# A change to a kernel

A Trainium2 kernel in raw Bass. Each change is traced through the code before it is run; then its result is given, and at the end why.

## The inputs

From the reference program:

~~~python
D_MODEL = 1024
BATCH = 1
SEQ = 128
DEPTH = 2
DEC_BATCH = 1
DEC_SEQ = 512
PAST_LEN = 128
GRID_W = 64
HEAD_DIM = 64
N_HEADS = 8
N_KV_HEADS = 2
ATTN_WIDTH = N_HEADS * HEAD_DIM
KV_WIDTH = N_KV_HEADS * HEAD_DIM
POOL_WIDTH = D_MODEL - ATTN_WIDTH
POOL_WINDOWS = (2, 4, 8, 16)
N_POOL_GROUPS = 4
POOL_GROUP_DIM = POOL_WIDTH // N_POOL_GROUPS
IN_WIDTH = ATTN_WIDTH + 2 * KV_WIDTH + POOL_WIDTH
D_FF = 2816
CONV_WIDTH = 3
Q_BLOCK = 128
ROPE_THETA = 10000.0
EPS = 1e-6
N_MOD = 6
kernel_name = 'hybrid_attn_pool_diffusion_trunk'
_drawn_inputs = setup_inputs
def setup_inputs(seed: int = 0) -> dict:
    key = jax.random.key(seed)
    ks = jax.random.split(key, 24)
    nrm = jax.random.normal
    f32 = jnp.float32
    d = D_MODEL
    return {
        'x_prompt': nrm(ks[0], (BATCH, SEQ, d), f32),
        'x_sample': nrm(ks[1], (DEC_BATCH, DEC_SEQ, d), f32),
        'cache_k': nrm(ks[2], (DEC_BATCH, DEPTH, PAST_LEN, N_KV_HEADS, HEAD_DIM), f32),
        'cache_v': nrm(ks[3], (DEC_BATCH, DEPTH, PAST_LEN, N_KV_HEADS, HEAD_DIM), f32),
        'c': nrm(ks[4], (DEC_BATCH, d), f32),
        'c_ctx': nrm(ks[5], (d,), f32),
        'w_mod': nrm(ks[6], (DEPTH, d, N_MOD * d), f32) * (0.5 * d ** -0.5),
        'b_mod': nrm(ks[7], (DEPTH, N_MOD * d), f32) * 0.01,
        'norm1_g': 1.0 + 0.05 * nrm(ks[8], (DEPTH, d), f32),
        'w_in': nrm(ks[9], (DEPTH, d, IN_WIDTH), f32) * d ** -0.5,
        'q_norm_g': 1.0 + 0.05 * nrm(ks[10], (DEPTH, HEAD_DIM), f32),
        'k_norm_g': 1.0 + 0.05 * nrm(ks[11], (DEPTH, HEAD_DIM), f32),
        'w_pool': nrm(ks[12], (DEPTH, N_POOL_GROUPS, POOL_GROUP_DIM, POOL_GROUP_DIM), f32) * POOL_GROUP_DIM ** -0.5,
        'pool_scale': 1.0 + 0.05 * nrm(ks[13], (DEPTH, POOL_WIDTH), f32),
        'w_out': nrm(ks[14], (DEPTH, d, d), f32) * d ** -0.5,
        'norm2_g': 1.0 + 0.05 * nrm(ks[15], (DEPTH, d), f32),
        'w_up': nrm(ks[16], (DEPTH, d, 2 * D_FF), f32) * d ** -0.5,
        'conv_w': nrm(ks[17], (DEPTH, CONV_WIDTH, 2 * D_FF), f32) * CONV_WIDTH ** -0.5,
        'conv_b': nrm(ks[18], (DEPTH, 2 * D_FF), f32) * 0.01,
        'w_down': nrm(ks[19], (DEPTH, D_FF, d), f32) * D_FF ** -0.5,
        'final_norm_g': 1.0 + 0.05 * nrm(ks[20], (d,), f32),
    }
def setup_inputs(seed=0):
    import zlib
    import numpy as np
    out = dict(_drawn_inputs(seed))
    spreads = {}
    factors = {'cache_k': 8.0,
     'cache_v': 6.665,
     'b_mod': 3.696,
     'q_norm_g': 8.0,
     'pool_scale': 3.926,
     'conv_b': 8.0}
    for name, (base, spread) in spreads.items():
        noise = np.random.default_rng([zlib.crc32(name.encode()), seed]).standard_normal(out[name].shape)
        drawn = base * np.exp(spread * noise) if base else spread * noise
        out[name] = __import__('jax').numpy.asarray(drawn.astype(out[name].dtype))
    for name, factor in factors.items():
        out[name] = (out[name] * factor).astype(out[name].dtype)
    return out
~~~

## The kernel

This version passes the check below. Parts that the changes do not touch are left out, as marked.

~~~python
from contextlib import ExitStack
import numpy as np
import concourse.bass as bass
from concourse import mybir
F32 = mybir.dt.float32
F32R = mybir.dt.float32r
ALU = mybir.AluOpType
ACT = mybir.ActivationFunctionType
AX_X = mybir.AxisListType.X
P = 128
HALF = P // 2
QUAD = 32
# ... lines 13 to 19 left out
def shape_constants(n_prompt, n_sample, head_dim):
    ident = np.eye(P, dtype=np.float32)
# ... lines 22 to 37 left out
    fold = np.tile(np.eye(QUAD), (P // QUAD, P // QUAD))
# ... lines 39 to 41 left out
def build(nc, x_prompt, x_sample, cache_k, cache_v, c, c_ctx, w_mod, b_mod, norm1_g, w_in,
          q_norm_g, k_norm_g, w_pool, pool_scale, w_out, norm2_g, w_up, conv_w, conv_b,
          w_down, final_norm_g, consts, y_prompt, y_sample, new_k, new_v):
    DEPTH, D, IN_WIDTH = w_in.shape
    TP, TS = x_prompt.shape[1], x_sample.shape[1]
    T = TP + TS
    PAST = cache_k.shape[2]
    HD = cache_k.shape[4]
    KV = cache_k.shape[3] * HD
    NPOOL = w_pool.shape[1]
    AW = D - NPOOL * P
# ... lines 53 to 55 left out
    NK = D // P
    NT = T // P
    NQ = AW // P
    NF = FF // P
    NG = 2
    FG = NF // NG
# ... lines 62 to 66 left out
    HALVES = ((0, EDGE), (EDGE, T))
    A_LO, A_HI = EDGE, T
    A_TILES, B_TILES = range(EDGE // P, NT), range(EDGE // P)
    SEG_A, SEG_B = ((1, EDGE, T),), ((0, 0, TP), (1, TP, EDGE))
    N_IN, N_OUT = IN_WIDTH // P, NK
    PER_GROUP = 2 * FG + NK
    PER_LAYER = N_IN + N_OUT + NG * PER_GROUP
    IN_U, IN_K, IN_V, IN_Q = 0, NPOOL, NPOOL + 1, NPOOL + 2
    IN_COLUMN = [AW + 2 * KV + P * g for g in range(NPOOL)] + [AW, AW + KV] + [P * t for t in range(NQ)]
    NE = 1 + NQ
    E_TILE = [IN_K] + [IN_Q + t for t in range(NQ)]
    def tile_in(L):
        return L * PER_LAYER
# ... lines 80 to 88 left out
        at = 0 if b == 1 else NH // 2
        UNITS += [(b, h) for h in range(at)] + [(0, 2 * (b - 1) + i) for i in range(2)] + [(b, h) for h in range(at, NH)]
    NU = len(UNITS)
    GROUPS = []
# ... lines 93 to 96 left out
    GROUP_END = {end: i for i, (end, _, _) in enumerate(GROUPS)}
    with ExitStack() as ctx:
        def sb(name, shape, dt=F32, at=ctx):
            return at.enter_context(nc.sbuf_tensor(name, shape, dt))
        def sem(name):
            return ctx.enter_context(nc.semaphore(name))
        x = sb("x", [P, NK, T])
        w_raw = sb("w_raw", [P, 2, FG, P])
        w_hi = sb("w_hi", [P, 2, FG, P], F32R)
        w_lo = sb("w_lo", [P, 2, FG, P], F32R)
        mod_raw = sb("mod_raw", [P, 2, D])
# ... lines 108 to 123 stand in the diff
        k_out = sb("k_out", [P, P])
        sq = sb("sq", [P, 2, T])
        ssum = sb("ssum", [P, T])
        v_feat = sb("v_feat", [P, T])
        prob = [sq[:, 0, :], sq[:, 1, :], v_feat[:, :]]
# ... lines 129 to 132 left out
        first_rows = mod_acc[:, 1, :].rearrange("p (s c) -> p s c", s=2)
        first_gain = sb("first_gain", [P, NK])
        first_sum = sb("first_sum", [P, 2, 4, 2])
# ... lines 136 to 142 stand in the diff
            with ExitStack() as own:
                xin = sb("xin", [P, NT, D], at=own)
                rows = sb("rows", [P, DEPTH, 3, P], at=own)
                cond_rows = sb("cond_rows", [2 * NK, P], at=own)
                N_FIRST = 3
                w_first = sb("w_first", [P, N_FIRST, 2, NK, 2 * P], at=own)
                xhat = xin[:, :, :].rearrange("p b d -> p (b d)").rearrange("p (k t) -> p k t", k=NK)
            with ExitStack() as own:
                norm_t = sb("norm_t", [P, 2, T], at=own)
            with ExitStack() as own:
# ... lines 153 to 160 left out
                w_third_in = [t[:, :, :].rearrange("p g t -> p (g t)")[:, 0:NK * P].rearrange("p (k n) -> p k n", k=NK)
# ... lines 162 to 177 left out
        pair = [ctx.enter_context(nc.psum_tensor(f"pair{i}", [P, 2 * 512], F32)) for i in range(4)]
        LIN0 = 512 - EDGE
        lin = [pair[i][:, LIN0:LIN0 + T] for i in range(4)]
# ... lines 181 to 184 left out
        N_ROWS = (114, 88, 52)
        assert 2 * NF == 44 and NK == 8
        def v(L, place, i, n=1):
            return vec[:, L, place[0], ds(place[1] + i, n)]
        s_const, s_rows, s_x = sem("const_loaded"), sem("rows_loaded"), [sem(f"x_loaded{b}") for b in range(5)]
        s_crow = sem("cond_rows_loaded")
        s_vec_t, s_vec = sem("vec_transposed"), sem("vec_ready")
        s_cond, s_eps = sem("cond_ready"), sem("eps_ready")
        s_xt, s_xe, s_xe_dve = sem("x_transposed"), sem("x_evacuated"), sem("x_evacuated_by_vector")
# ... lines 194 to 200 stand in the diff
        s_gain, s_mfirst = sem("gain_ready"), sem("first_used")
        s_xsq = sem("x_squares_summed")
# ... lines 203 to 208 left out
        s_stat, s_sd, s_rstd, s_bc = sem("stat_done"), sem("std_ready"), sem("rstd_ready"), sem("rstd_spread")
        s_nt, s_hhi, s_h = sem("normed"), sem("h_hi_ready"), sem("h_ready")
# ... lines 211 to 237 left out
        w_in_v = [w_in[L].rearrange("(k p) n -> p k n", p=P) for L in range(DEPTH)]
# ... lines 239 to 246 left out
        def o_place(G):
            _, b, pairs = GROUPS[G]
# ... lines 249 to 269 left out
        def up_result(g, j, s):
            return lin[2 + s if g == 0 and isinstance(j, int) and j == 1 else s]
        def e_of(n):
            return E_TILE.index(n) if n in E_TILE else None
# ... lines 274 to 281 stand in the diff
            return L * (1 + NG) * NK
        def upd_down(L, g):
            return upd_out(L) + (1 + g) * NK
        @block.sync
        def _(sp):
            def load_w(n, s, src, nk):
                if not isinstance(n, int) or n >= 2:
                    sp.wait_ge(s_wlo, n - 1)
                sp.dma_start(w_raw[:, s, 0:nk, :], src).then_inc(s_raw[s], 16)
            def load_mod(C, k, s):
                if C is None:
                    return
                if not isinstance(k, int) or unit(C, k) >= 2:
                    sp.wait_ge(s_macc, 2 * k + (2 * unit(C, 0) - 2))
                L, ch = C // N_MOD, C % N_MOD
                sp.dma_start(mod_raw[:, s, :], w_mod[L, ds(k * P, P), ch * D:(ch + 1) * D]).then_inc(s_mraw[s], 16)
            def load_first(f):
                if f >= N_FIRST:
                    sp.wait_ge(s_mfirst, f - N_FIRST + 1)
                for h in range(2):
                    for ch in range(2):
                        src = w_mod[0][h * D // 2:(h + 1) * D // 2, ch * D + f * 2 * P:ch * D + (f + 1) * 2 * P]
                        sp.dma_start(w_first[:, f % N_FIRST, ch, h * NK // 2:(h + 1) * NK // 2, :],
                                     src.rearrange("(i p) n -> p i n", p=P)).then_inc(s_first[2 * f + h], 16)
# ... lines 306 to 311 stand in the diff
                    sp.wait_ge(s_second, k - 1)
                sp.dma_start(second_place[k % 2], w_mod[0, k * P:(k + 1) * P, 2 * D:4 * D]).then_inc(s_sld[k % 2], 16)
            def load_in(L, n):
                load_w(tile_in(L) + n, n % 2, w_in_v[L][:, :, IN_COLUMN[n]:IN_COLUMN[n] + P], NK)
            def load_out(L, m):
                load_w(tile_out(L) + m, m % 2, w_out_v[L][:, :, m * P:(m + 1) * P], NK)
            for i, src in enumerate((c_ctx, c.rearrange("a d -> (a d)"))):
                sp.dma_start(cond_rows[i * NK:(i + 1) * NK, :], src.rearrange("(r c) -> r c", c=P)).then_inc(s_crow, 16)
            sp.dma_start(ident, consts[:, 0:P]).then_inc(s_const0, 16)
            sp.dma_start(fold, consts[:, n_const - P:n_const]).then_inc(s_const0, 16)
            for b in range(NT):
                src = x_prompt[0] if b == 0 else x_sample[0, (b - 1) * P:b * P, :]
                sp.dma_start(xin[:, b, :], src).then_inc(s_x[b], 16)
# ... lines 325 to 337 stand in the diff
                sp.dma_start(past[:, 0, :], cache_k[0, L].rearrange("t h d -> t (h d)")).then_inc(s_past, 16)
                sp.dma_start(past[:, 1, :], cache_v[0, L].rearrange("t h d -> t (h d)")).then_inc(s_past, 16)
                sp.dma_start(wp[:, :, :], w_pool[L].rearrange("g c d -> c g d")).then_inc(s_wp, 16)
                for n in range(N_IN):
                    if L == 0 and 2 <= n < NK:
                        load_second(n)
                    if n + 4 < N_IN:
                        load_in(L, n + 4)
                    else:
                        load_out(L, n + 4 - N_IN)
                if L == 0:
                    sp.wait_ge(s_second, NK)
# ... lines 350 to 401 left out
            for i, b in enumerate(Y_VECTOR):
                sp.wait_ge(s_yn, i + 1)
                dst = y_prompt[0] if b == 0 else y_sample[0, (b - 1) * P:b * P, :]
# ... lines 405 to 407 left out
        def _(pool):
# ... lines 409 to 423 left out
            def sq_slot(m):
                return sq[:, m % 2, :]
            def add_halves(i):
                pool.wait_ge(s_ss, adds(i - 1) + NK - 2)
                pool.wait_ge(s_sqa, 2 * i - 1)
                pool.tensor_tensor(ssum[:, A_LO:A_HI], ssum[:, A_LO:A_HI], sq[:, 0, A_LO:A_HI], ALU.add).then_inc(s_ssa, 1)
                for m in range(NK - 2, NK if i % 2 == 1 else NK - 1):
                    pool.wait_ge(s_ss, adds(i - 1) + m)
# ... lines 432 to 437 stand in the diff
                else:
                    pool.wait_ge(s_mfirst, NK // 2)
                    pool.wait_ge(s_sd, 1)
                    pool.wait_ge(s_xt, NK)
                    pool.wait_ge(s_vec, DEPTH)
                for at in (0, U_P + TP, U_S + TS):
                    pool.memset(u[:, :, at:at + PAD], 0.0).then_inc(s_upad, 1)
# ... lines 445 to 451 stand in the diff
                    for r in range(g + 1):
                        left, right = (1, 0) if r == 0 else (2 ** (r - 1), 2 ** (r - 1))
                        lo, hi = lo + left, hi - right
                        dst = tree[:, r % 2, :]
                        if r == 0 and L * NPOOL + g > 0:
                            pool.wait_ge(s_pooled, L * NPOOL + g)
                        if r > 0:
                            pool.wait_ge(s_tstep, done)
                        pool.tensor_tensor(dst[:, lo:hi], src[:, lo - left:hi - left], src[:, lo + right:hi + right],
                                           ALU.add).then_inc(s_tstep, 1)
                        done += 1
                        src = dst
                    pool.wait_ge(s_tstep, done)
                    for s, (at, n) in enumerate(((U_P, TP), (U_S, TS))):
                        for e_, a0 in enumerate((at, at + n - PAD)):
                            pool.tensor_tensor(src[:, a0:a0 + PAD], src[:, a0:a0 + PAD], edge[:, g, s, e_, :],
                                               ALU.mult).then_inc(s_tree, 1)
                for e in range(NE):
                    E = L * NE + e
# ... lines 471 to 476 stand in the diff
                    pool.wait_ge(s_rp, 2 * E + 2)
                    pool.tensor_tensor(tgt, tgt, rope[:, 1, :], ALU.add).then_inc(s_qk, 1)
                    if e == Q_POOL:
                        pool.wait_ge(s_qk, E + 1)
                        for i in range(2):
# ... lines 482 to 485 left out
                            pool.tensor_tensor(q_st[o:o + HALF, 2 * (e - 1) + i, :], qk[a:a + HALF, e % 3, :],
                                               q_st[a:a + HALF, 2 * (e - 1) + i, :].bitcast(F32),
                                               ALU.subtract).then_inc(s_qp, 1)
# ... lines 489 to 493 left out
                for g in range(NG):
                    def gate(j, L=L, g=g):
# ... lines 496 to 498 left out
                        pool.tensor_tensor(silu_a[:, :], silu_a[:, :], conv[:, 1, :], ALU.mult).then_inc(s_act, 1)
# ... lines 500 to 502 left out
                        pool.tensor_tensor(act_lo[:, j, :], silu_a[:, :], act_hi[:, j, :].bitcast(F32),
                                           ALU.subtract).then_inc(s_alo, 1)
# ... lines 505 to 511 left out
        def _(act_e):
            def hi(n, s, nk):
                act_e.wait_ge(s_raw[s], 16 * slot_loads(n, s))
                if not isinstance(n, int) or n >= 2:
# ... lines 516 to 528 stand in the diff
                act_e.wait_ge(s_xupd, upd)
                if m >= 2:
# ... lines 531 to 533 left out
                act_e.activation(sq[:, m % 2, :], x[:, m, :], ACT.Square).then_inc(s_sq, 1)
            def squares_a(i, m):
                act_e.wait_ge(s_xa, 2 * (i - 1) + m - (NK - 3))
                act_e.wait_ge(s_ss, adds(i - 1) + m - 1)
                act_e.activation(sq[:, m % 2, A_LO:A_HI], x[:, m, A_LO:A_HI], ACT.Square).then_inc(s_sqa, 1)
            def squares_b(i, upd, m):
                act_e.wait_ge(s_xupd, upd + m + 1)
                act_e.wait_ge(s_ss, adds(i - 1) + m - 1)
                act_e.activation(sq[:, m % 2, 0:EDGE], x[:, m, 0:EDGE], ACT.Square).then_inc(s_sq, 1)
# ... lines 543 to 583 left out
            for src, at, n, t in ((b_mod, 0, 48, 0), (conv_b, 48, 44, 0), (norm1_g, 92, NK, 0), (norm2_g, 100, NK, 0),
                                  (pool_scale, 108, NPOOL, 0)):
                act_e.dma_start(rows[at:at + n, :, t, :], src.rearrange("l (r c) -> r l c", c=P)).then_inc(s_rows, 16)
            act_e.wait_ge(s_vec_t, 1)
# ... lines 588 to 591 left out
            for src, at in ((q_norm_g, 112), (k_norm_g, 113)):
                for i in range(2):
                    act_e.dma_start(rows[at:at + 1, :, 0, i * HD:(i + 1) * HD],
                                    src.rearrange("l (r c) -> r l c", r=1)).then_inc(s_rows, 16)
            for tap, (t, at) in enumerate(V_TAP):
                act_e.dma_start(rows[at:at + 2 * NF, :, t, :],
                                conv_w[:, tap, :].rearrange("l (r c) -> r l c", c=P)).then_inc(s_rows, 16)
            for L in range(DEPTH):
                act_e.dma_start(rows[44:44 + NK, L, 2, :], final_norm_g.rearrange("(r c) -> r c", c=P)).then_inc(s_rows, 16)
            for b in range(NT):
                act_e.wait_ge(s_x[b], 16)
                if b >= 2:
                    act_e.wait_ge(s_xsq, b - 1)
                act_e.activation(mod_raw[:, b % 2, :], xin[:, b, :],
                                 ACT.Square, accum_out=rtok[:, b:b + 1]).then_inc(s_xsq, 1)
# ... lines 607 to 630 stand in the diff
                    act_e.wait_ge(s_h, 2 * (k - 1))
                for ci, a, b in SEG:
                    act_e.activation(sq[:, k % 2, a:b], xhat[:, k, a:b], ACT.Identity,
                                     scale=gain[:, 0, 0, ci, k:k + 1],
# ... lines 635 to 643 stand in the diff
                def q_std():
                    act_e.wait_ge(s_qst, (L + 1) * NE)
                    act_e.activation(rq[:, 0, :], pair[3][:, 0:NQ * NT * 2], ACT.Sqrt, bias=eps[:, 1:2],
                                     scale=1.0 / (HD * SCALE ** 2)).then_inc(s_qsd, 1)
                def q_hi(e, heads=(0, 1)):
                    act_e.wait_ge(s_qk, L * NE + e + 1)
                    for i in heads:
                        a = i * HALF
                        act_e.activation(q_st[a:a + HALF, 2 * (e - 1) + i, :], qk[a:a + HALF, e % 3, :],
                                         ACT.Copy).then_inc(s_qs_hi, 1)
                for n in range(N_IN):
                    N = tile_in(L) + n
                    if L == 0 and n == NK + 1:
                        act_e.wait_ge(s_second, NK)
                        act_e.activation(second_rows, pair[3][:, 512:1024], ACT.Copy).then_inc(s_srow, 1)
                    act_e.wait_ge(s_lin, N + 1)
# ... lines 660 to 712 left out
                for i in range(NU + 4):
# ... lines 714 to 731 left out
                    if i - 4 in GROUP_END:
                        src, dst = o_place(GROUP_END[i - 4])
# ... lines 734 to 745 left out
                for g in range(NG):
                    def up_iter(j, nxt, nk, L=L, g=g):
                        n = (L * NG + g) * FG + j
                        base = tile_up(L, g)
# ... lines 750 to 818 left out
        def _(dve):
# ... lines 820 to 823 left out
            def o_low(L, G):
                src, dst = o_place(G)
                dve.wait_ge(s_ohi, L * NO + G + 1)
                dve.tensor_tensor(in_lo[dst], src, in_hi[dst].bitcast(F32), ALU.subtract).then_inc(s_olo, 1)
            def lo(n, s, nk):
# ... lines 829 to 835 stand in the diff
            def mod_unit(C, k, s, conds=(0, 1)):
                if C is None:
                    return
                half = k // 2 if isinstance(k, int) else (k - s) // 2
                mod_unit_at(C, k, s, half, isinstance(k, int) and k == 0, conds)
            def mod_unit_at(C, k, s, half, first, conds=(0, 1)):
# ... lines 842 to 846 left out
                for ci in conds:
                    if first:
                        dve.tensor_scalar(mod_acc[:, ci, :], mod_raw[:, s, :], cond[:, ci, 0:1], None,
                                          ALU.mult).then_inc(s_macc, 1)
                    else:
                        dve.wait_ge(s_macc, 2 * k + (2 * unit(C, 0) + ci - 1))
                        dve.scalar_tensor_tensor(out=mod_acc[:, ci, :], in0=mod_raw[:, s, :],
                                                 scalar=cond[:, ci, ds(k, 1)], in1=mod_acc[:, ci, :],
                                                 op0=ALU.mult, op1=ALU.add).then_inc(s_macc, 1)
# ... lines 856 to 959 left out
            def residual_b(N, s, L, ch, m):
                dve.wait_ge(s_lin, N + 1)
                for ci, a, b in SEG_B:
                    ins = dve.scalar_tensor_tensor(out=x[:, m, a:b], in0=lin[s][:, a:b],
                                                   scalar=mod[:, L, ch, ci, m:m + 1], in1=x[:, m, a:b],
                                                   op0=ALU.mult, op1=ALU.add)
                ins.then_inc(s_xupd, 1)
            def residual(N, s, L, ch, m):
                dve.wait_ge(s_lin, N + 1)
                for ci, a, b in SEG:
                    ins = dve.scalar_tensor_tensor(out=x[:, m, a:b], in0=lin[s][:, a:b],
                                                   scalar=mod[:, L, ch, ci, m:m + 1], in1=x[:, m, a:b],
                                                   op0=ALU.mult, op1=ALU.add)
# ... lines 973 to 980 stand in the diff
                if k in XE_SCALAR:
# ... lines 982 to 991 stand in the diff
                    ins = dve.tensor_scalar(mod[:, 0, 0, :, m], first_sum[:, f % 2, m % 2, :], v(0, V_BMOD, m), None, ALU.add)
                    if m == NK - 1:
                        ins.then_inc(s_mod, 2)
# ... lines 995 to 1017 stand in the diff
                    dve.reciprocal(k_rstd[:, :], k_rstd[:, :]).then_inc(s_qrs, 1)
                    dve.wait_ge(s_qrs, 2 * L + 1)
                    dve.wait_ge(s_free, L * (N_IN - NPOOL) + 1)
                    for d, a, b in ((keys[:, 0:TP], 0, TP), (keys[:, TP + PAST:], TP, T)):
                        ins = dve.scalar_tensor_tensor(out=d, in0=qk[:, 0, a:b], scalar=v(L, V_KG, 0),
                                                       in1=k_rstd[:, a:b], op0=ALU.mult, op1=ALU.mult)
                    ins.then_inc(s_kn, 1)
                    dve.wait_ge(s_kn, L + 1)
                def q_recip():
# ... lines 1027 to 1029 left out
                    dve.tensor_scalar(rq[:, 1, :], rq[:, 0, :], -1.0, None, ALU.mult).then_inc(s_nrq, 1)
                def shuffle(e):
                    E = L * NE + e
                    if e > 0:
                        dve.wait_ge(s_free, L * (N_IN - NPOOL) + E_TILE[e] - IN_K + 1)
# ... lines 1035 to 1038 left out
                def q_low(e, heads=(0, 1)):
                    for i in heads:
                        a, o = i * HALF, (1 - i) * HALF
                        dve.wait_ge(s_qs_hi, 2 * (L * NS + Q_OWN.index(e)) + i + 1)
                        dve.tensor_tensor(q_st[o:o + HALF, 2 * (e - 1) + i, :], qk[a:a + HALF, e % 3, :],
                                          q_st[a:a + HALF, 2 * (e - 1) + i, :].bitcast(F32),
                                          ALU.subtract).then_inc(s_qs, 1)
                def window_end(g):
                    dve.wait_ge(s_tree, 4 * (L * NPOOL + g + 1))
# ... lines 1048 to 1052 left out
                def pool_low(g):
                    dve.wait_ge(s_phi, L * NPOOL + g + 1)
                    dve.scalar_tensor_tensor(out=in_lo[:, NQ + g, :], in0=pooled_place[g], scalar=v(L, V_PS, g),
                                             in1=in_hi[:, NQ + g, :].bitcast(F32), op0=ALU.mult,
                                             op1=ALU.subtract).then_inc(s_plo, 1)
                for n in range(N_IN):
                    N = tile_in(L) + n
                    dve.wait_ge(s_lin, N + 1)
                    if n < NPOOL:
                        if n == 0:
                            dve.wait_ge(s_upad, 3 * (L + 1))
                        src = lin[2 if n == 2 else n % 2]
                        dve.tensor_copy(u[:, n, U_P:U_P + TP], src[:, 0:TP]).then_inc(s_u, 1)
# ... lines 1066 to 1072 stand in the diff
                        shuffle(0)
                    if 2 <= n < 2 + NPOOL:
                        window_end(n - 2)
                    if n == IN_Q + 1:
                        for g in range(KV // HD):
                            for i, a in enumerate((g * HALF, (1 - g) * HALF)):
                                dve.wait_ge(s_ks_hi, (L * 2 + g) * 2 + 1)
                                own = slice(g * HALF, (g + 1) * HALF)
                                dve.tensor_tensor(k_lo[a:a + HALF, g, :], keys[own, :], k_hi[own, g, :].bitcast(F32),
                                                  ALU.subtract).then_inc(s_ks, 1)
# ... lines 1083 to 1140 left out
                for g in range(NG):
                    base = tile_up(L, g)
# ... lines 1143 to 1219 left out
        def _(pe):
# ... lines 1221 to 1227 left out
            def linear(n, s, nk, rhs_hi, rhs_lo, dst=None, wait_k=None, order=None):
                pe.wait_ge(s_wlo, n + 1)
                order = list(order or range(nk))
                for k in order:
                    if wait_k is not None:
                        wait_k(k)
                    ins = split_matmul(lin[s] if dst is None else dst, s, k, rhs_hi, rhs_lo, k, k == order[0], k == order[-1])
                ins.then_inc(s_lin, 1)
            def product(dst, w, rhs, start, stop, halves=HALVES):
# ... lines 1237 to 1267 stand in the diff
                    pe.wait_ge(s_wlo, n + s + 1)
                    pe.wait_ge(s_xupd, upd + NK - 3 + s)
# ... lines 1270 to 1273 left out
                    for at, k in enumerate(order):
                        for r, (w, rhs) in enumerate(((w_hi, rhs_hi), (w_hi, rhs_lo), (w_lo, rhs_hi))):
                            ins = product(lin[s], w[:, s, k, :], rhs[:, k, :], at == 0 and r == 0,
# ... lines 1277 to 1341 left out
            def stat_half(i, half):
                tiles = A_TILES if half == 0 else B_TILES
# ... lines 1344 to 1378 left out
            def keep_busy(n, dst=pair[2][:, 0:P]):
                for _ in range(n):
                    pe.matmul(dst, ident, ident, start=True, stop=True)
# ... lines 1382 to 1395 left out
            def y_transpose_b(m):
# ... lines 1397 to 1401 left out
                for b in B_TILES:
                    dst = pair[2][:, b * P:(b + 1) * P] if m == NK - 2 else y_rest(b)
                    ins = pe.transpose(dst, yf[:, m % 2, b * P:(b + 1) * P], ident)
                ins.then_inc(s_yt7, 1)
            y_hooks = {(0, 0): lambda: y_transpose(NK - 3), (0, 6): y_transpose_a, (1, 5): lambda: y_transpose_b(NK - 2)}
# ... lines 1407 to 1416 stand in the diff
                    ins = pe.matmul(first_bank(f)[i * QUAD:(i + 1) * QUAD, :].rearrange("p (c n) -> p c n", c=2),
                                    cond_cols[:, 4 * h + i, :], w_first[:, f % N_FIRST, :, 4 * h + i, :],
                                    start=h == 0, stop=h == 1)
                if h == 1:
                    ins.then_inc(s_mfirst, 1)
            def first_columns(f):
                pe.wait_ge(s_frow, f + 1)
                for t in range(4):
                    ins = pe.transpose(first_bank(f)[:, t * P:(t + 1) * P], first_rows[:, f % 2, t * P:(t + 1) * P], ident)
                ins.then_inc(s_fcol, 1)
# ... lines 1427 to 1434 left out
            pe.transpose(pair[2][:, 0:2 * NK], cond_rows[:, :], ident[0:2 * NK, 0:2 * NK]).then_inc(s_vec_t, 1)
            pe.wait_ge(s_c32, 1)
            pe.wait_ge(s_cond, 1)
            def x_emptied(k):
                if k in XE_SCALAR:
# ... lines 1440 to 1466 stand in the diff
                    ins = product(lin[2], head_ones, sq[:, E % 2, :], True, True)
                else:
                    if E % NE == 1:
                        pe.wait_ge(s_qsd, 2 * (E // NE) + 1)
                    for b in range(NT):
                        c = ((E % NE - 1) * NT + b) * 2
                        ins = pe.matmul(pair[3][:, c:c + 2], sq[:, E % 2, b * P:(b + 1) * P], head_ones[:, 0:P:HD],
                                        start=True, stop=True)
# ... lines 1475 to 1493 stand in the diff
                                False)
                for n in range(3, N_IN):
                    if n - 2 < IN_K:
                        pe.wait_ge(s_u, 2 * (L * NPOOL + n - 1))
                    else:
                        pe.wait_ge(s_free, L * (N_IN - NPOOL) + n - 1 - IN_K)
                    linear(tile_in(L) + n, n % 2, NK, in_hi, in_lo)
# ... lines 1501 to 1511 left out
                    if n == IN_Q:
                        pe.wait_ge(s_qsd, 2 * L + 1)
                        pe.wait_ge(s_free, L * (N_IN - NPOOL) + IN_V - IN_K + 1)
# ... lines 1515 to 1639 left out
                for g in range(NG):
                    base = tile_up(L, g)
# ... lines 1642 to 1681 left out
def kernel(**inputs):
# ... lines 1683 to 1691 left out
    db, ds_, _ = inputs['x_sample'].shape
# ... lines 1693 to 1703 left out
~~~

## The check

Each version is built for the chip and then run in the instruction-level simulator with its race detector on. The run must end, and the outputs must be finite and agree with the reference within bounds. A version can fail by a data race, a semaphore race, a deadlock, NaN or inf, wrong values, a read of memory that it has not written, or a refusal by the build. The simulator fills memory that was never written with NaN and refuses most reads of bytes that still belong to an earlier tile. The race detector takes semaphore waits and drains, with what follows from them, as order. Queue order serves between TensorE's matmuls and transposes, except in the row-tile case below; on another engine it does not order a compute instruction's write after an earlier compute instruction's read, whatever the distance. It also counts as data races, when nothing orders them, two engines on one PSUM bank and 32-partition quadrant, reads included; two matmuls from different row tiles of one tiling mode into one bank and quadrant; and two Pool instructions in which different Q7 cores both read or both write the same 16 partitions, the cores being counted from each operand's start partition. A wait on an engine's compute instruction covers its earlier compute instructions. Most reads of SBUF or PSUM bytes last written under another tensor's name are refused, padding included.

## Change 1, to the kernel above

~~~diff
--- before.py
+++ after.py
@@ -108,16 +108,23 @@
         mod_acc = sb("mod_acc", [P, 2, D])
         mod_part = sb("mod_part", [P, 2, D // QUAD])
         n_const = consts.shape[1]
-        cst = sb("cst", [P, n_const])
+        cst = sb("cst", [P, 3 * P])
+        with ExitStack() as own:
+            third_hi = sb("third_hi", [P, NK, P], F32R, at=own)
+        turn = sb("turn", [P, 2 * TS])
+        n_edge = n_const - 4 * P - 2 * TS
+        tail = sb("tail", [P, n_edge + P])
         ident, head_ones, ones = (cst[:, i * P:(i + 1) * P] for i in range(3))
-        cos, sin = (cst[:, 3 * P + i * TS:3 * P + (i + 1) * TS] for i in range(2))
-        fold = cst[:, n_const - P:n_const]
-        edge = cst[:, 3 * P + 2 * TS:n_const - P].rearrange("p (g s e c) -> p g s e c", g=NPOOL, s=2, e=2)
+        cos, sin = (turn[:, i * TS:(i + 1) * TS] for i in range(2))
+        fold = tail[:, n_edge:n_edge + P]
+        edge = tail[:, 0:n_edge].rearrange("p (g s e c) -> p g s e c", g=NPOOL, s=2, e=2)
         vec = sb("vec", [P, DEPTH, 3, P])
         mod = sb("mod", [P, DEPTH, N_MOD, 2, NK])
         gain = sb("gain", [P, DEPTH, 2, 2, NK])
         cond = sb("cond", [P, 2, NK])
         eps = sb("eps", [P, 2])
+        with ExitStack() as own:
+            third_lo = sb("third_lo", [P, NK, P], F32R, at=own)
         wp = sb("wp", [P, NPOOL, P])
         past = sb("past", [P, 2, P])
         val = sb("val", [P, NT, P])
@@ -136,7 +143,10 @@
         second_place = [t[:, :, :].rearrange("p s d -> p (s d)") for t in (mod_raw, mod_acc)]
         second_rows = mod_acc[:, 0, 0:512]
         Y_SCALAR, Y_VECTOR = [4, 1], [3, 0, 2]
-        XE_SCALAR, XE_VECTOR = [4, 6], [0, 1, 2, 3, 5, 7]
+        XE_SCALAR, XE_VECTOR = [3, 5, 7], [0, 1, 2, 4, 6]
+        assert 2 * TS == NK * P
+        third_raw = mod_raw[:, 1, :].rearrange("p (k n) -> p k n", k=NK)
+        spread_x = v_feat[:, :]
         with ExitStack() as inputs:
             in_hi = sb("in_hi", [P, NK, T], F32R, at=inputs)
             in_lo = sb("in_lo", [P, NK, T], F32R, at=inputs)
@@ -194,7 +204,8 @@
         s_c32, s_c32z = sem("cond_columns_ready"), sem("cond_columns_cleared")
         s_frow, s_fcol, s_fmod = sem("first_rows_copied"), sem("first_columns_done"), sem("first_feature_ready")
         s_fgain, s_fsum = sem("first_gain_ready"), sem("first_columns_summed")
-        s_xhat = sem("x_scaled")
+        s_xhat, s_spread, s_turn = sem("x_scaled"), sem("rstd_copied"), sem("rotation_loaded")
+        s_third = sem("third_loaded")
         s_raw = [sem(f"w_loaded{i}") for i in range(2)]
         s_whi, s_wlo = sem("w_hi_ready"), sem("w_lo_ready")
         s_lin, s_free = sem("lin_done"), sem("lin_free")
@@ -274,8 +285,16 @@
         def own_place(n):
             t = n % PER_LAYER
             if t == 2:
-                return w_third_in
+                return w_third_in if n > PER_LAYER else (third_hi[:, :, :], third_lo[:, :, :])
             return w_own_up[2 * (t - N_IN - N_OUT):2 * (t - N_IN - N_OUT) + 2]
+        def own_raw(n):
+            return third_raw if n == 2 else w_raw[:, n % 2, 0:NK, :]
+        def xt_place(k):
+            return (pair[0], pair[1], pair[3])[k % 3]
+        def vec_place(t):
+            return pair[2][:, 512 + t * P:512 + t * P + N_ROWS[t]]
+        def first_bank(f):
+            return pair[2][:, 0:512] if f == 0 else pair[3][:, f % 2 * 512:(f % 2 + 1) * 512]
         def adds(i):
             return i * NK - i // 2
         def upd_out(L):
@@ -306,6 +325,7 @@
             def load_second(k):
                 if k == 0:
                     sp.wait_ge(s_xsq, NT)
+                    sp.wait_ge(s_wlo, 3)
                 elif k == 1:
                     sp.wait_ge(s_fcol, NK // 2)
                 else:
@@ -325,13 +345,18 @@
             load_first(0)
             for n in range(2):
                 load_in(0, n)
-            for f in range(1, NK // 2):
+            sp.wait_ge(s_xsq, 4)
+            load_first(1)
+            sp.dma_start(third_raw, w_in_v[0][:, :, IN_COLUMN[2]:IN_COLUMN[2] + P]).then_inc(s_third, 16)
+            for f in range(2, NK // 2):
                 load_first(f)
-            for n in range(2, 4):
-                load_in(0, n)
-            sp.dma_start(cst[:, P:n_const - P], consts[:, P:n_const - P]).then_inc(s_const, 16)
+            load_in(0, 3)
+            sp.dma_start(cst[:, P:3 * P], consts[:, P:3 * P]).then_inc(s_const, 16)
+            sp.dma_start(tail[:, 0:n_edge], consts[:, 3 * P + 2 * TS:n_const - P]).then_inc(s_const, 16)
             load_second(0)
             load_second(1)
+            sp.wait_ge(s_lin, 3)
+            sp.dma_start(turn[:, :], consts[:, 3 * P:3 * P + 2 * TS]).then_inc(s_turn, 16)
             for L in range(DEPTH):
                 if L > 0:
                     sp.wait_ge(s_o, L * NU)
@@ -432,6 +457,9 @@
                     pool.wait_ge(s_sq, (i - 1) * NK + m + 1)
                     pool.tensor_tensor(ssum[:, 0:EDGE], ssum[:, 0:EDGE], sq[:, m % 2, 0:EDGE], ALU.add).then_inc(s_ss, 1)
             pool.memset(cond_cols, 0.0).then_inc(s_c32z, 1)
+            pool.wait_ge(s_raw[1], 16)
+            pool.wait_ge(s_whi, 1)
+            pool.tensor_copy(w_hi[:, 1, 0:NK, :], w_raw[:, 1, 0:NK, :]).then_inc(s_whi, 1)
             for L in range(DEPTH):
                 if L > 0:
                     pool.wait_ge(s_lin, tile_in(L))
@@ -445,7 +473,7 @@
                 done = L * sum(range(1, NPOOL + 1))
                 pool.wait_ge(s_upad, 3 * (L + 1))
                 if L == 0:
-                    pool.wait_ge(s_const, 16)
+                    pool.wait_ge(s_const, 16 * 2)
                 for g in range(NPOOL):
                     pool.wait_ge(s_u, 2 * (L * NPOOL + g + 1))
                     src, lo, hi = u[:, g, :], 0, U_W
@@ -471,6 +499,8 @@
                     tgt = keys[:, TP + PAST:TP + PAST + TS] if e == 0 else qk[:, e % 3, TP:T]
                     if E > 0:
                         pool.wait_ge(s_qk, E)
+                    else:
+                        pool.wait_ge(s_turn, 16)
                     pool.wait_ge(s_shuf, E + 1)
                     pool.tensor_tensor(rope[:, 1, :], rope[:, 0, :], sin, ALU.mult).then_inc(s_rp, 1)
                     pool.tensor_tensor(tgt, tgt, cos, ALU.mult).then_inc(s_rp, 1)
@@ -516,13 +546,18 @@
                     act_e.wait_ge(s_lin, n - 1)
                 act_e.activation(w_hi[:, s, 0:nk, :], w_raw[:, s, 0:nk, :], ACT.Copy).then_inc(s_whi, 1)
             def slot_loads(n, s):
-                return n // 2 + 1 if isinstance(n, int) else (n - s) // 2 + 1
+                if isinstance(n, int) and n < 2:
+                    return 1
+                return (n // 2 if isinstance(n, int) else (n - s) // 2) + s
             def hi_own(n):
                 s = n % 2
-                act_e.wait_ge(s_raw[s], 16 * slot_loads(n, s))
-                act_e.activation(own_place(n)[0], w_raw[:, s, 0:NK, :], ACT.Copy).then_inc(s_whi, 1)
+                if n == 2:
+                    act_e.wait_ge(s_third, 16)
+                else:
+                    act_e.wait_ge(s_raw[s], 16 * slot_loads(n, s))
+                act_e.activation(own_place(n)[0], own_raw(n), ACT.Copy).then_inc(s_whi, 1)
             def hi_at(base, i, s, nk):
-                act_e.wait_ge(s_raw[s], 16 * (i + (base // 2 + 1)))
+                act_e.wait_ge(s_raw[s], 16 * (i + (base // 2 + s)))
                 act_e.wait_ge(s_lin, 2 * i + (base + s - 1))
                 act_e.activation(w_hi[:, s, 0:nk, :], w_raw[:, s, 0:nk, :], ACT.Copy).then_inc(s_whi, 1)
             def squares(i, upd, m):
@@ -607,24 +642,27 @@
             act_e.wait_ge(s_eps, 2)
             act_e.wait_ge(s_xsq, NT)
             act_e.activation(rtok[:, :], rtok[:, :], ACT.Sqrt, bias=eps[:, 0:1], scale=1.0 / D).then_inc(s_sd, 1)
+            def first_copied(f):
+                act_e.wait_ge(s_mfirst, f + 1)
+                if f >= 2:
+                    act_e.wait_ge(s_fcol, f - 1)
+                act_e.activation(first_rows[:, f % 2, :], first_bank(f), ACT.Copy).then_inc(s_frow, 1)
+            def vec_copied(L):
+                act_e.wait_ge(s_vec_t, L + 2)
+                for t in range(3):
+                    ins = act_e.activation(vec[:, L, t, 0:N_ROWS[t]], vec_place(t), ACT.Copy)
+                ins.then_inc(s_vec, 1)
             for k in XE_SCALAR:
+                if k == XE_SCALAR[-1]:
+                    vec_copied(0)
                 act_e.wait_ge(s_xt, k + 1)
-                act_e.activation(x[:, k, :], pair[k % 2][:, 0:T], ACT.Copy).then_inc(s_xe, 1)
+                act_e.activation(x[:, k, :], xt_place(k)[:, 0:T], ACT.Copy).then_inc(s_xe, 1)
+            first_copied(0)
+            act_e.wait_ge(s_bc, 1)
+            act_e.activation(spread_x, lin[3], ACT.Copy).then_inc(s_spread, 1)
             hi(0, 0, NK)
+            vec_copied(1)
             for k in range(NK):
-                if k == 0 or k % 2 == 1 and k + 1 < NK:
-                    f = (k + 1) // 2
-                    act_e.wait_ge(s_mfirst, f + 1)
-                    if f >= 2:
-                        act_e.wait_ge(s_fcol, f - 1)
-                    act_e.activation(first_rows[:, f % 2, :], pair[2][:, f % 2 * 512:(f % 2 + 1) * 512], ACT.Copy).then_inc(s_frow, 1)
-                if k == 0:
-                    for L in range(DEPTH):
-                        act_e.wait_ge(s_vec_t, L + 2)
-                        for t in range(3):
-                            ins = act_e.activation(vec[:, L, t, 0:N_ROWS[t]], pair[L][:, t * P:t * P + N_ROWS[t]], ACT.Copy)
-                        ins.then_inc(s_vec, 1)
-                    hi(1, 1, NK)
                 act_e.wait_ge(*((s_fmod, k + 1) if k < NK - 1 else (s_gain, 1)))
                 act_e.wait_ge(s_xhat, k + 1)
                 if k >= 2:
@@ -635,9 +673,11 @@
                                      bias=mod[:, 0, 0, ci, k:k + 1]).then_inc(s_nt, 1)
                 act_e.wait_ge(s_nt, 2 * (k + 1))
                 act_e.activation(in_hi[:, k, :], sq[:, k % 2, :], ACT.Copy).then_inc(s_hhi, 2)
+                if k % 2 == 1 and k + 1 < NK:
+                    first_copied((k + 1) // 2)
+                if k == 1:
+                    hi_own(2)
             for L in range(DEPTH):
-                if L == 0:
-                    hi_own(tile_in(L) + 2)
                 def k_std():
                     act_e.wait_ge(s_qst, L * NE + 1)
                     act_e.activation(k_rstd[:, :], lin[2], ACT.Sqrt, bias=eps[:, 0:1], scale=1.0 / HD).then_inc(s_qsd, 1)
@@ -829,7 +869,7 @@
                 dve.wait_ge(s_whi, n + 1)
                 if isinstance(n, int) and n in OWN:
                     hi_, lo_ = own_place(n)
-                    dve.tensor_tensor(lo_, w_raw[:, s, 0:nk, :], hi_.bitcast(F32), ALU.subtract).then_inc(s_wlo, 1)
+                    dve.tensor_tensor(lo_, own_raw(n), hi_.bitcast(F32), ALU.subtract).then_inc(s_wlo, 1)
                     return
                 dve.tensor_tensor(w_lo[:, s, 0:nk, :], w_raw[:, s, 0:nk, :], w_hi[:, s, 0:nk, :].bitcast(F32),
                                   ALU.subtract).then_inc(s_wlo, 1)
@@ -973,8 +1013,8 @@
                 ins.then_inc(s_xupd, 1)
             for k in XE_VECTOR:
                 dve.wait_ge(s_xt, k + 1)
-                dve.tensor_copy(x[:, k, :], pair[k % 2][:, 0:T]).then_inc(s_xe_dve, 1)
-                if k == XE_VECTOR[3]:
+                dve.tensor_copy(x[:, k, :], xt_place(k)[:, 0:T]).then_inc(s_xe_dve, 1)
+                if k == XE_VECTOR[2]:
                     dve.wait_ge(s_sd, 1)
                     dve.reciprocal(rtok[:, :], rtok[:, :]).then_inc(s_rstd, 1)
             def scaled_x(k):
@@ -982,10 +1022,10 @@
                     dve.wait_ge(s_xe, XE_SCALAR.index(k) + 1)
                 else:
                     dve.wait_ge(s_xe_dve, XE_VECTOR.index(k) + 1)
-                dve.tensor_tensor(xhat[:, k, :], x[:, k, :], lin[3], ALU.mult).then_inc(s_xhat, 1)
+                dve.tensor_tensor(xhat[:, k, :], x[:, k, :], spread_x, ALU.mult).then_inc(s_xhat, 1)
             def first_mod(f):
                 dve.wait_ge(s_fcol, f + 1)
-                part = pair[2][:, f % 2 * 512:(f % 2 + 1) * 512].rearrange("p (t j r) -> p t r j", t=4, j=4)
+                part = first_bank(f).rearrange("p (t j r) -> p t r j", t=4, j=4)
                 dve.tensor_reduce(first_sum[:, f % 2, :, :], part[:, :, 0:2, :], AX_X, ALU.add).then_inc(s_fsum, 1)
                 dve.wait_ge(s_fsum, f + 1)
                 for m in (2 * f, 2 * f + 1):
@@ -995,23 +1035,26 @@
                     dve.tensor_scalar(gain[:, 0, 0, :, m], first_sum[:, f % 2, 2 + m % 2, :], v(0, V_N1, m),
                                       first_gain[:, m:m + 1], ALU.mult, ALU.add)\
                        .then_inc(*((s_fmod, 1) if m < NK - 1 else (s_gain, 1)))
-            dve.wait_ge(s_bc, 1)
-            for k in range(2):
-                scaled_x(k)
-            lo(0, 0, NK)
+            dve.wait_ge(s_spread, 1)
+            scaled_x(0)
             dve.wait_ge(s_vec, 1)
             dve.scalar_tensor_tensor(out=first_gain[:, :], in0=v(0, V_BMOD, NK, NK), scalar=1.0, in1=v(0, V_N1, 0, NK),
                                      op0=ALU.add, op1=ALU.mult).then_inc(s_fgain, 1)
             dve.wait_ge(s_fgain, 1)
             first_mod(0)
-            lo(1, 1, NK)
+            lo(0, 0, NK)
+            scaled_x(1)
             for k in range(NK):
+                dve.wait_ge(s_hhi, 2 * (k + 1))
+                dve.tensor_tensor(in_lo[:, k, :], sq[:, k % 2, :], in_hi[:, k, :].bitcast(F32), ALU.subtract).then_inc(s_h, 2)
+                if k == 0:
+                    lo(1, 1, NK)
                 if k + 2 < NK:
                     scaled_x(k + 2)
                 if k % 2 == 1 and k + 1 < NK:
                     first_mod((k + 1) // 2)
-                dve.wait_ge(s_hhi, 2 * (k + 1))
-                dve.tensor_tensor(in_lo[:, k, :], sq[:, k % 2, :], in_hi[:, k, :].bitcast(F32), ALU.subtract).then_inc(s_h, 2)
+                if k == 1:
+                    lo(2, 0, NK)
             for L in range(DEPTH):
                 def k_norm():
                     dve.wait_ge(s_qsd, 2 * L + 1)
@@ -1066,7 +1109,7 @@
                         dve.tensor_copy(u[:, n, U_S:U_S + TS], src[:, TP:T]).then_inc(s_u, 1)
                     if n >= IN_Q:
                         shuffle(e_of(n))
-                    if L == 0 or n > 0:
+                    if n > 0:
                         lo(N + 2, n % 2, NK)
                     if e_of(n - 1) == 0:
                         k_norm()
@@ -1237,31 +1280,6 @@
                 for a, e in halves:
                     ins = pe.matmul(dst[:, a:e], w, rhs[:, a:e], start=start, stop=stop)
                 return ins
-            def linear_pair(n, nk, rhs_hi, rhs_lo, wait_hi, wait_lo, ahead, between):
-                for k in range(nk):
-                    ahead(k)
-                    if k == 0:
-                        pe.wait_ge(s_wlo, n + 2)
-                    wait_hi(k)
-                    for s in range(2):
-                        product(lin[s], w_hi[:, s, k, :], rhs_hi[:, k, :], k == 0, False)
-                        product(lin[s], w_lo[:, s, k, :], rhs_hi[:, k, :], False, False)
-                    between(k)
-                    wait_lo(k)
-                    for s in range(2):
-                        ins = product(lin[s], w_hi[:, s, k, :], rhs_lo[:, k, :], False, k == nk - 1)
-                        if k == nk - 1:
-                            ins.then_inc(s_lin, 1)
-            def linear_third(n, nk, rhs_hi, rhs_lo, dst):
-                w, w_low = own_place(n)
-                pe.wait_ge(s_whi, n + 1)
-                for k in range(nk):
-                    product(dst, w[:, k, :], rhs_hi[:, k, :], k == 0, False)
-                    product(dst, w[:, k, :], rhs_lo[:, k, :], False, False)
-                pe.wait_ge(s_wlo, n + 1)
-                for k in range(nk):
-                    ins = product(dst, w_low[:, k, :], rhs_hi[:, k, :], False, k == nk - 1)
-                ins.then_inc(s_lin, 1)
             HALF_A, HALF_B = HALVES[1:], HALVES[:1]
             def last_two(i, n, upd, nk, rhs_hi, rhs_lo, order, C):
                 for s in range(2):
@@ -1407,10 +1425,10 @@
             def h_wait(i):
                 return (lambda k: pe.wait_ge(s_hhi, 2 * (i * NK + k + 1)),
                         lambda k: pe.wait_ge(s_h, 2 * (i * NK + k + 1)))
-            def first_bank(f):
-                return pair[2][:, f % 2 * 512:(f % 2 + 1) * 512]
             def first_sums(f, h):
                 pe.wait_ge(s_first[2 * f + h], 16 * 2)
+                if h == 0 and f == 1:
+                    pe.wait_ge(s_spread, 1)
                 if f >= 2 and h == 0:
                     pe.wait_ge(s_fsum, f - 1)
                 for i in range(4):
@@ -1440,27 +1458,34 @@
                     pe.wait_ge(s_xe, XE_SCALAR.index(k) + 1)
                 else:
                     pe.wait_ge(s_xe_dve, XE_VECTOR.index(k) + 1)
+            def vec_turned(L):
+                if L > 0:
+                    pe.wait_ge(s_vec, L)
+                for t in range(3):
+                    ins = pe.transpose(vec_place(t), rows[0:N_ROWS[t], L, t, :], ident[0:N_ROWS[t], 0:N_ROWS[t]])
+                ins.then_inc(s_vec_t, 1)
+            N_ROW_DMAS = 5 + 4 + 3 + DEPTH
             for k in range(NK):
-                if k >= 2:
-                    x_emptied(k - 2)
+                if k >= 3:
+                    x_emptied(k - 3)
                 for b in range(NT):
                     if k == 0:
                         pe.wait_ge(s_x[b], 16)
-                    ins = pe.transpose(pair[k % 2][:, b * P:(b + 1) * P], xin[:, b, k * P:(k + 1) * P], ident)
+                    ins = pe.transpose(xt_place(k)[:, b * P:(b + 1) * P], xin[:, b, k * P:(k + 1) * P], ident)
                 ins.then_inc(s_xt, 1)
+                if k == 5:
+                    pe.wait_ge(s_rows, 16 * N_ROW_DMAS)
+                    vec_turned(0)
+                    first_sums(0, 0)
+            first_sums(0, 1)
             pe.wait_ge(s_rstd, 1)
+            x_emptied(5)
             spread_tiles(range(NT)).then_inc(s_bc, 1)
-            for h in range(2):
-                first_sums(0, h)
-            N_ROW_DMAS = 5 + 4 + 3 + DEPTH
-            pe.wait_ge(s_rows, 16 * N_ROW_DMAS)
-            for L in range(DEPTH):
-                x_emptied(NK - 2 + L)
-                for t in range(3):
-                    ins = pe.transpose(pair[L][:, t * P:t * P + N_ROWS[t]], rows[0:N_ROWS[t], L, t, :],
-                                       ident[0:N_ROWS[t], 0:N_ROWS[t]])
-                ins.then_inc(s_vec_t, 1)
             first_columns(0)
+            vec_turned(1)
+            for k in (6, 7):
+                x_emptied(k)
+            keep_busy(12, pair[0][:, 0:P])
             def q_stat(E):
                 pe.wait_ge(s_qsq, E + 1)
                 if E % NE == 0:
@@ -1475,19 +1500,52 @@
                 ins.then_inc(s_qst, 1)
             for L in range(DEPTH):
                 if L == 0:
+                    opening = [(lin[s], w_hi[:, s, :, :], w_lo[:, s, :, :]) for s in range(2)] + [(lin[2], third_hi, third_lo)]
+                    def opened_hi(k, tiles):
+                        pe.wait_ge(s_hhi, 2 * (k + 1))
+                        for t in tiles:
+                            if k == 0:
+                                pe.wait_ge(s_wlo, t + 1)
+                            dst, w, l = opening[t]
+                            product(dst, w[:, k, :], in_hi[:, k, :], k == 0, False)
+                            product(dst, l[:, k, :], in_hi[:, k, :], False, False)
+                    def opened_lo(k, tiles):
+                        pe.wait_ge(s_h, 2 * (k + 1))
+                        for t in tiles:
+                            dst, w, _ = opening[t]
+                            ins = product(dst, w[:, k, :], in_lo[:, k, :], False, k == NK - 1)
+                            if k == NK - 1:
+                                ins.then_inc(s_lin, 1)
+                    opened_hi(0, (0, 1))
+                    opened_lo(0, (0, 1))
+                    first_sums(1, 0)
+                    first_sums(1, 1)
+                    opened_hi(1, (0, 1))
+                    first_columns(1)
+                    opened_lo(1, (0, 1))
+                    pe.wait_ge(s_fsum, 1)
                     pe.wait_ge(s_vec, DEPTH)
-                    keep_busy(6, pair[0][:, 0:P])
-                    def first_ahead(k):
-                        f = k // 2 + 1 if k % 2 == 0 else k // 2 + 2
-                        if k == 0:
-                            first_sums(1, 0)
-                        if f < NK // 2:
-                            first_sums(f, 1 if k % 2 == 0 else 0)
-                    def first_between(k):
-                        if k % 2 == 0 and k // 2 + 1 < NK // 2:
-                            first_columns(k // 2 + 1)
-                    linear_pair(tile_in(L), NK, in_hi, in_lo, *h_wait(2 * L), first_ahead, first_between)
-                    linear_third(tile_in(L) + 2, NK, in_hi, in_lo, lin[2])
+                    for k in range(2):
+                        opened_hi(k, (2,))
+                        opened_lo(k, (2,))
+                    first_sums(2, 0)
+                    opened_hi(2, (0, 1, 2))
+                    opened_lo(2, (0, 1, 2))
+                    first_sums(2, 1)
+                    opened_hi(3, (0, 1, 2))
+                    first_columns(2)
+                    opened_lo(3, (0, 1, 2))
+                    first_sums(3, 0)
+                    opened_hi(4, (0, 1, 2))
+                    opened_lo(4, (0, 1, 2))
+                    first_sums(3, 1)
+                    opened_hi(5, (0, 1, 2))
+                    first_columns(3)
+                    opened_lo(5, (0, 1, 2))
+                    for k in range(6, NK):
+                        opened_hi(k, (0, 1, 2))
+                        opened_lo(k, (0, 1, 2))
+                    pe.wait_ge(s_fsum, NK // 2)
                     mod_second(0)
                 else:
                     first_three(2 * L, tile_in(L), [(w_hi[:, s, :, :], w_lo[:, s, :, :]) for s in range(2)] + [w_third_in],
~~~

### Trace

1. Hunks in order.
- Buffers: `cst` shrinks to 3P columns; `turn` holds cos/sin, `tail` holds edge and fold. `third_hi` is closed just before `turn`, `third_lo` just before `wp`, `past`, `val`.
- `XE_SCALAR`/`XE_VECTOR` are redistributed; `third_raw` is `mod_raw[:, 1]`; `spread_x` is `v_feat`.
- New semaphores `s_spread`, `s_turn`, `s_third`. New helpers `own_raw`, `xt_place` (pairs 0, 1, 3), `vec_place` (pair 2 upper bank), `first_bank` (pair 2 lower, then pair 3).
- Sync queue: reordered loads, tile 2 into `third_raw`, two `s_const` DMAs, `turn` after `s_lin` 3.
- Pool: copies tile 1's high part, waits `s_const` 32 and `s_turn`.
- Scalar: load counts, vec and first-row copies moved, `hi_own(2)` at k=1.
- Vector: reordered loop, `lo(2)` at k=1, no `lo` at n=0.
- TensorE: three-deep transposes, explicit opening of tiles 0 to 2.

2. Do the aliased bytes hold? `third_hi` is 8·128 fp32, 4 KiB; `turn` is 2·512 fp32, 4 KiB. The `turn` DMA comes after `sp.wait_ge(s_lin, 3)`, raised by tile 2's last matmul. Scalar writes and Vector reads `third_hi` before `s_wlo` 3, which TensorE awaits first. Pool then waits `s_turn` 16 at E=0, ahead of `sin` and `cos`. `third_lo` is overlaid by `wp` (2 KiB), `past` (1 KiB) and the front of `val`; the first two are DMAs later on the same queue behind the `s_lin` wait, and `val` depends on the later value tile. Each new name is written before its reads. Space does not grow.

3. Is `mod_raw[:, 1]` free for `third_raw`? Squares use slot b%2, so b=1 and b=3; `sp.wait_ge(s_xsq, 4)` covers both, and b=4 uses slot 0. `load_second(0)` overwrites all of `mod_raw`, but now awaits `s_xsq` NT and `s_wlo` 3, which follows both readers (`hi_own(2)`, `lo(2)`). Closed.

4. Load counts. `s_raw[0]` counts tiles 0, 4, 6, ...: tile 4 needs 32, and `4//2+0` = 2. `s_raw[1]`: tile 3 needs 32, and `3//2+1` = 2. Tile 80: `80//2` = 40, one below the old 41, as one load left that slot. The layer has 10+8+60 = 78 tiles, so bases stay even and `base//2+s` agrees.

5. `s_whi` has two incrementing engines. Scalar's `hi(0)` gives 1; Pool waits 1 and gives 2; `hi_own(2)` gives 3. Could `hi_own(2)` come before Pool and satisfy `lo(1)`'s wait for 2 wrongly? At k=1 Scalar first runs `first_copied(1)`, awaiting `s_mfirst` 2. That increment is in `first_sums(1, 1)`, behind `opened_hi(0, (0, 1))`, which waits `s_wlo` 2. So `lo(1)` and Pool's copy are ordered before `hi_own(2)`. Pool's input was awaited on `s_raw[1]` 16; tile 3's load waits `s_wlo` 2, so neither its count nor its data intrudes. Both operands are SBUF, which suits Pool.

6. `s_const` receives two DMAs. The Trainium skill's DMA page warns that two in flight on one semaphore can fill an intermediate count, so only the total is safe: Pool waits 32. `q_stat` itself shows no wait on it; its path includes left-out lines. Vector's `window_end(0)` at n=2 follows Pool's edge product, itself behind 32, and key work comes later, so the printed chain orders `head_ones`. A further waiter in left-out lines cannot be checked.

7. Transpose banks. k=0,3,6 use pair 0; 1,4,7 pair 1; 2,5 pair 3. TensorE awaits `x_emptied(k-3)` before reuse. Spreading into `lin[3]` waits `x_emptied(5)`. After `x_emptied(6)` and `(7)`, `keep_busy` uses pair 0. Scalar copies `lin[3]` after `s_bc`, and `first_sums(1, 0)` awaits `s_spread` before touching pair 3. `xhat` overlays `xin`; `scaled_x(0)` awaits `s_spread`, after `s_bc`, hence after all `xin` transposes.

8. Pair 2. `first_bank(0)` is its lower bank, `vec_place` its upper, so the PSUM page's bank rule is kept while Scalar copies vec and TensorE works below. `vec_turned(1)` waits `s_vec` 1. `lin[2]` crosses both banks; tile 2 starts only after `s_fsum` 1 and `s_vec` 2, covering Vector's reduce and both Scalar copies.

9. Pair 3. f=1 takes the upper bank, f=2 the lower, f=3 the upper again. f=3 awaits `s_fsum` 2. Column transposes overwrite after `s_frow`. The half-summed groups at f=2 and f=3 stay open across openings, but those write pairs 0 to 2, so no start flag clears them. `mod_second(0)` follows `s_fsum` 4.

10. Progress by hand. Start: Scalar empties k=3 and 5, runs `vec_copied(0)` (given at TensorE's k=5), empties k=7. TensorE's k=6 needs 3, k=7 needs Vector's 4: no cycle. `first_sums(0, 1)` precedes the spread, so `first_copied(0)` can run before Scalar awaits `s_bc`. TensorE's `first_columns(0)` and `vec_turned(1)` then feed `first_mod(0)` and `vec_copied(1)`.
Loop k=0: Vector supplies `s_xhat` 1 and `s_fmod` 1,2; Scalar gives `s_hhi` 2; Vector gives `s_h` 2 and `lo(1)`; TensorE passes. k=1: Scalar gives `s_hhi` 4 before asking for `s_mfirst` 2, which needs only `s_h` 2. TensorE's `first_columns(1)` feeds `first_mod(1)`, then `lo(2)`, then tile 2.

11. Middle trip k=3: Scalar gives `s_hhi` 8, then awaits `s_mfirst` 3, which needs `s_h` 6 only. `first_columns(2)` needs `s_frow` 3; Vector gave `s_h` 8 before `first_mod(2)`. k=5 repeats with f=3. Last trip k=7 awaits `s_gain`, given in `first_mod(3)`. Sync's `load_first(3)` needs `s_mfirst` 1, `load_in(0, 3)` `s_wlo` 2, `load_second(0)` 3, `load_second(1)` `s_fcol` 4, then `s_lin` 3; none is needed earlier by what it awaits.

12. Reuse. `sq` slots: Scalar at k=2 awaits `s_h` 2. `first_sum` slot 0 at f=2 is rewritten behind `s_fcol` 3, reached after Scalar consumed `s_fmod` 4. `v_feat` is read until k=7, and Scalar there awaits `s_xhat` 8. Tile 3's `lo` at n=1 follows `lo(2)`, so `s_wlo` counts run 1, 2, 3, 4; skipping n=0 matches. Accumulation for each opening tile starts once per half and stops at k=7, raising `s_lin` in order 0, 1, 2.

13. No fault found on printed lines. The riskiest new access is Pool's share of `s_whi`, closed by `pe.wait_ge(s_wlo, t + 1)` ahead of `first_sums(1, 1)`; next is the `third_hi`/`turn` overlay, closed by `sp.wait_ge(s_lin, 3)`. What remains is an unseen `s_const` waiter. The forecast is a pass.

Verdict before the run: it passes the check (chance of passing: 80 in 100).

### Result

The version passed the check. It also gave the right result on a Trainium2 chip.

## Why change 1 passed

A near version failed with a data race:

~~~text
PsumBankConflict: PSUM bank conflict (core 0): DVE READ(pair3) and the earlier Activation READ(pair3) both use PSUM bank 6, partitions 0-31, and nothing orders them: the earlier instruction is Activation instruction #31 and engine DVE is only synchronized with Activation instructions through #24.
Prior Instruction I-1236 : ACT Activation wait:S[rstd_spread]>=1 out=[dt.float32@v_feat_set:[[640, 128], [1, 640]]] in=[dt.float32@pair3_set+128:[[1024, 128], [1, 640]], 0, 1, 0] func=ActivationFunctionType.Copy  update:S[rstd_copied]++1
[cut]
~~~

From that version to this one:

~~~diff
--- before.py
+++ after.py
@@ -659,7 +659,7 @@
                 act_e.activation(x[:, k, :], xt_place(k)[:, 0:T], ACT.Copy).then_inc(s_xe, 1)
             first_copied(0)
-            hi(0, 0, NK)
             act_e.wait_ge(s_bc, 1)
             act_e.activation(spread_x, lin[3], ACT.Copy).then_inc(s_spread, 1)
+            hi(0, 0, NK)
             vec_copied(1)
             for k in range(NK):
@@ -1023,7 +1023,5 @@
                 else:
                     dve.wait_ge(s_xe_dve, XE_VECTOR.index(k) + 1)
-                if k == 1:
-                    dve.wait_ge(s_spread, 1)
-                dve.tensor_tensor(xhat[:, k, :], x[:, k, :], lin[3] if k == 0 else spread_x, ALU.mult).then_inc(s_xhat, 1)
+                dve.tensor_tensor(xhat[:, k, :], x[:, k, :], spread_x, ALU.mult).then_inc(s_xhat, 1)
             def first_mod(f):
                 dve.wait_ge(s_fcol, f + 1)
@@ -1038,5 +1036,5 @@
                                       first_gain[:, m:m + 1], ALU.mult, ALU.add)\
                        .then_inc(*((s_fmod, 1) if m < NK - 1 else (s_gain, 1)))
-            dve.wait_ge(s_bc, 1)
+            dve.wait_ge(s_spread, 1)
             scaled_x(0)
             dve.wait_ge(s_vec, 1)
@@ -1431,5 +1429,4 @@
                 pe.wait_ge(s_first[2 * f + h], 16 * 2)
                 if h == 0 and f == 1:
-                    pe.wait_ge(s_xhat, 1)
                     pe.wait_ge(s_spread, 1)
                 if f >= 2 and h == 0:
~~~

The place most easily broken is the spread of the reciprocal deviations in `lin[3]`, which lies in pair 3. Two engines could want that bank at once: Scalar, copying it with `act_e.activation(spread_x, lin[3], ACT.Copy)`, and Vector, scaling x.

In the near version `scaled_x(0)` read `lin[3]` itself after only `dve.wait_ge(s_bc, 1)`. Scalar's copy waited on the same `s_bc`, so nothing ordered the two reads. The message names this pair: the prior instruction is Scalar's copy of pair 3 into `v_feat`, the later one a Vector read of pair 3, on bank 6, partitions 0-31. The rule, from the check and the PSUM page, is that two engines on one bank and quadrant collide, reads against reads included.

This version makes Scalar the only reader. Vector waits `dve.wait_ge(s_spread, 1)`, the copy's own increment, and `scaled_x` takes `spread_x` from SBUF for every k. TensorE's later write of pair 3 in `first_sums(1, 0)` awaits `s_spread` 1, which now covers every reader of the spread, so the dropped `s_xhat` wait is not needed. Moving `hi(0, 0, NK)` after the copy shortens Vector's wait on `s_spread`.

The trace in hindsight. The forecast was right. Step 7 decided it: it covers the near version's bank, noting that the copy follows `s_bc`, that `scaled_x(0)` awaits `s_spread`, and that `first_sums(1, 0)` does too. It did not say that a direct Vector read of `lin[3]` would collide with Scalar's read, and step 13 ranked the `s_whi` share and the `third_hi` overlay as riskier.

Step 6's doubt over `s_const` was fair: the printed `q_stat` waits only `s_qsq` and, where `E % NE == 1`, `s_qsd`, and its calls and the lines that raise `s_qsq` are left out. For the same reason its claim that "the printed chain orders `head_ones`" goes further than the printed lines show. The pass settles that doubt for the check. Step 2's order for `val` rested on left-out lines. The other recounts hold: tile 4 needs 32, tile 80 needs 40 loads, 78 tiles in a layer.

To carry over. When a change copies a PSUM result to SBUF on one engine for another to use, check that the other engine waits on the copy, and that any read it makes of the PSUM result itself is ordered against the copy's read, since two engines' reads of one bank and quadrant also collide when nothing orders them.
